# A change to a kernel

A Trainium2 kernel in Tile. Each change is traced through the code before it is run; then its result is given, and at the end why.

## The inputs

From the reference program:

~~~python
D_MODEL = 1024
BATCH = 1
SEQ = 1024
DEPTH = 1
DEC_BATCH = 1
DEC_SEQ = 64
PAST_LEN = 128
CHUNK = 64
PLE_DIM = 256
W_A = D_MODEL
N_BLOCKS_A = 16
BLOCK_A = W_A // N_BLOCKS_A
CONV_W = 4
LRU_C = 8.0
N_HEADS_B = 16
HEAD_DIM = 64
W_B = N_HEADS_B * HEAD_DIM
Q_BLOCK = 128
N_BRANCH = 2
D_IN_TOTAL = 2 * W_A + 4 * W_B + N_HEADS_B + N_BRANCH * D_MODEL
EPS = 1e-6
kernel_name = "hawk_fox_parallel_stream_step"
_drawn_inputs = setup_inputs
def setup_inputs(seed: int = 0) -> dict:
    key = jax.random.key(seed)
    ks = jax.random.split(key, 32)
    f32 = jnp.float32
    nrm = lambda k, shape, s=1.0: (jax.random.normal(k, shape, f32) * s)
    u_a = jax.random.uniform(ks[20], (DEPTH, W_A), f32, minval=0.9, maxval=0.999)
    a0 = u_a ** (1.0 / LRU_C)
    return {
        "x_prompt": nrm(ks[0], (BATCH, SEQ, D_MODEL)),
        "x_sample": nrm(ks[1], (DEC_BATCH, DEC_SEQ, D_MODEL)),
        "p_prompt": nrm(ks[2], (DEPTH, BATCH, SEQ, PLE_DIM)),
        "p_sample": nrm(ks[3], (DEPTH, DEC_BATCH, DEC_SEQ, PLE_DIM)),
        "cache_k": nrm(ks[4], (DEPTH, DEC_BATCH, PAST_LEN, N_HEADS_B, HEAD_DIM)),
        "cache_v": nrm(ks[5], (DEPTH, DEC_BATCH, PAST_LEN, N_HEADS_B, HEAD_DIM)),
        "cache_logf": jax.nn.log_sigmoid(3.0 + nrm(ks[6], (DEPTH, DEC_BATCH, PAST_LEN, N_HEADS_B))),
        "state_h": nrm(ks[7], (DEPTH, DEC_BATCH, W_A), 0.5),
        "state_conv": nrm(ks[8], (DEPTH, DEC_BATCH, CONV_W - 1, W_A)),
        "w_in": nrm(ks[9], (DEPTH, D_MODEL, D_IN_TOTAL), D_MODEL ** -0.5),
        "conv_w": nrm(ks[10], (DEPTH, CONV_W, W_A), 0.5),
        "conv_b": nrm(ks[11], (DEPTH, W_A), 0.01),
        "w_rg_a": nrm(ks[12], (DEPTH, N_BLOCKS_A, BLOCK_A, BLOCK_A), BLOCK_A ** -0.5),
        "b_rg_a": nrm(ks[13], (DEPTH, W_A), 0.01),
        "w_rg_x": nrm(ks[14], (DEPTH, N_BLOCKS_A, BLOCK_A, BLOCK_A), BLOCK_A ** -0.5),
        "b_rg_x": nrm(ks[15], (DEPTH, W_A), 0.01),
        "a_param": jnp.log(a0) - jnp.log1p(-a0),
        "b_f": 3.0 + nrm(ks[16], (DEPTH, N_HEADS_B), 0.5),
        "w_branch": nrm(ks[17], (DEPTH, N_BRANCH, W_A, D_MODEL), W_A ** -0.5),
        "w_o": nrm(ks[18], (DEPTH, D_MODEL, D_MODEL), D_MODEL ** -0.5),
        "g_pre": 1.0 + nrm(ks[19], (DEPTH, D_MODEL), 0.01),
        "g_post": 1.0 + nrm(ks[21], (DEPTH, D_MODEL), 0.01),
        "w_ple_gate": nrm(ks[22], (DEPTH, D_MODEL, D_MODEL), D_MODEL ** -0.5),
        "w_ple_proj": nrm(ks[23], (DEPTH, PLE_DIM, D_MODEL), PLE_DIM ** -0.5),
        "g_ple": 1.0 + nrm(ks[24], (DEPTH, D_MODEL), 0.01),
    }
def setup_inputs(seed=0):
    import zlib
    import numpy as np
    out = dict(_drawn_inputs(seed))
    spreads = {}
    factors = {'cache_logf': 14.419,
     'b_rg_a': 46.096,
     'b_rg_x': 42.548,
     'g_pre': 5.664,
     'g_post': 42.057,
     'g_ple': 64.0,
     'state_conv': 2.946,
     'conv_b': 5.969}
    for name, (base, spread) in spreads.items():
        noise = np.random.default_rng([zlib.crc32(name.encode()), seed]).standard_normal(out[name].shape)
        drawn = base * np.exp(spread * noise) if base else spread * noise
        out[name] = __import__('jax').numpy.asarray(drawn.astype(out[name].dtype))
    for name, factor in factors.items():
        out[name] = (out[name] * factor).astype(out[name].dtype)
    return out
~~~

## The kernel

This version passes the check below. Parts that the changes do not touch are left out, as marked.

~~~python
from collections import deque
import concourse.bass as bass
import concourse.tile as tile
from concourse import mybir
F32 = mybir.dt.float32
F32R = mybir.dt.float32r
AF = mybir.ActivationFunctionType
ALU = mybir.AluOpType
AX = mybir.AxisListType
P = 128
D = 1024
KT = D // P
SEQ = 1024
DEC = 64
T = SEQ + DEC
NBLK = SEQ // P
PAST = 128
NH = 16
HD = 64
NP = NH // 2
PLE = 256
EPS = 1e-6
NEG = -1e30
C_XA, C_GA, C_Q, C_K, C_V, C_GB, C_FL, C_MA, C_MB = (
    0, 1024, 2048, 3072, 4096, 5120, 6144, 6160, 7184)
CH = [(0, 364), (364, 364), (728, 360)]
VCH = [(0, 346), (346, 346), (692, 348)]
W_SC = 1092
GC = 364
LAT_S0, LAT_S1, LAT_T, LAT_V = 2500.0, 3200.0, 2500.0, 1500.0
AHEAD = 4000
WAKE = 32
GA_EARLY = (1, 3, 5)
LN1P = [1.0 / 15, 1.0 / 13, 1.0 / 11, 1.0 / 9, 1.0 / 7, 1.0 / 5, 1.0 / 3]
class Pool:
    def __init__(self, tc, **kw):
        self.guard = tc.tile_pool(**kw)
        self.pool = self.guard.__enter__()
    def tile(self, *a, **kw):
        return self.pool.tile(*a, **kw)
    def close(self):
        self.guard.__exit__(None, None, None)
def hybrid_step(tc, a, o):
    nc = tc.nc
    PSUM = bass.MemoryType.PSUM
    act, dve, pool, pe, sp = nc.scalar, nc.vector, nc.gpsimd, nc.tensor, nc.sync
    def sb(name, bufs=1, side=None):
        kw = {"side": side} if side else {}
        return Pool(tc, name=name, bufs=bufs, reuse_waits="tile", **kw)
    def ps(name, bufs=1):
        return Pool(tc, name=name, bufs=bufs, space=PSUM, reuse_waits="tile")
    def f(ap):
        return ap.bitcast(F32)
    def copy_act(out, in_, scale=1.0):
        act.activation(out=out, in_=in_, func=AF.Copy, scale=scale)
    def sub(eng, out, in0, in1):
        eng.tensor_tensor(out=out, in0=in0, in1=in1, op=ALU.subtract)
    dram = Pool(tc, name="dram", bufs=1, space=bass.MemoryType.DRAM)
    d_rows = dram.tile([NH, 6, SEQ], F32, name="d_rows")
    d_cs = dram.tile([2, NH, PAST + DEC], F32, name="d_cs")
    d_ma = dram.tile([KT, P, T], F32, name="d_ma")
    d_mb = dram.tile([KT, P, T], F32, name="d_mb")
    d_y = dram.tile([NP, P, T], F32, name="d_y")
    d_gb = dram.tile([KT, P, T], F32, name="d_gb")
    d_ga = dram.tile([KT, P, T], F32, name="d_ga")
    d_mix = dram.tile([KT, P, T], F32, name="d_mix")
    cst = sb("cst")
    warm = cst.tile([P, 1], F32, name="warm")
    dve.memset(warm[:, :], 1.0)
    act.activation(out=warm[:, :], in_=warm[:, :], func=AF.Sqrt)
    ident = cst.tile([P, P], F32, name="ident")
# ... lines 72 to 74 left out
    mask = cst.tile([P, P], F32, name="mask")
# ... lines 76 to 78 left out
    mask_s = cst.tile([P, PAST + DEC], F32, name="mask_s")
# ... lines 80 to 84 left out
    head_of = cst.tile([2, P], F32, name="head_of")
# ... lines 86 to 90 left out
    ones = cst.tile([P, PAST + DEC], F32, name="ones")
    pool.memset(ones[:, :], 1.0)
    vt = cst.tile([P, 96], F32, name="vt")
    sp4 = cst.tile([P, KT], F32, name="sp4")
    nsp8 = cst.tile([P, KT], F32, name="nsp8")
    fin = cst.tile([P, 8, KT], F32, name="fin")
    small = sb("small", bufs=2)
    def tiny(n, name, w=1, tag=None):
        return small.tile([P, w], F32, name=name, tag=tag or name)[:n, :]
    def rstd_of(ss, out, scale, tmp=None):
        n = ss.shape[0]
        v, y, t = tmp or [tiny(n, f"r_{c}") for c in "vyt"]
        dve.tensor_scalar(out=v, in0=ss, scalar1=scale, scalar2=EPS, op0=ALU.mult, op1=ALU.add)
        act.activation(out=y, in_=v, func=AF.Sqrt)
        dve.reciprocal(out=y, in_=y)
        dve.tensor_tensor(out=t, in0=y, in1=y, op=ALU.mult)
        dve.tensor_tensor(out=t, in0=t, in1=v, op=ALU.mult)
        dve.tensor_scalar(out=t, in0=t, scalar1=-0.5, scalar2=1.5, op0=ALU.mult, op1=ALU.add)
        dve.tensor_tensor(out=out, in0=y, in1=t, op=ALU.mult)
    def half_log1p_exp_neg_abs(pl, x, w, name):
        e, s, q = (pl.tile([P, w], F32, name=f"{name}_{k}")[:, :] for k in "esq")
# ... lines 112 to 122 left out
    def three(out, ah, al, bh, bl, start, stop):
        pe.matmul(out, ah, bh, start=start, stop=False)
        pe.matmul(out, ah, bl, start=False, stop=False)
        pe.matmul(out, al, bh, start=False, stop=stop)
    def passes(out, pairs):
        for i, ((ah, al), (bh, bl)) in enumerate(pairs):
            three(out, ah, al, bh, bl, i == 0, i == len(pairs) - 1)
    def passes_half(out, pairs):
        n = len(pairs)
        for i, (xhl, (bh, bl)) in enumerate(pairs):
            if i == 0:
                pe.matmul(out, xhl, bh, start=True, stop=False)
            pe.matmul(out[:DEC, :], xhl[:, :DEC], bl, start=False, stop=False)
            if i > 0:
                pe.matmul(out, xhl, bh, start=False, stop=(i == n - 1))
    def panel_steps(pl, wh, wl, xs, evac, chunks=CH):
        for c, (t0, n) in enumerate(chunks):
            acc = pl.tile([P, 512], F32, name="acc", tag="acc")
            for k in range(KT):
                three(acc[:, :n], wh[:, k, :], wl[:, k, :], xs[k][0][:, t0:t0 + n], xs[k][1][:, t0:t0 + n],
                      k == 0, k == KT - 1)
                if k == KT - 1:
                    evac(c, t0, n, acc[:, :n])
                yield
    def run(steps):
        for _ in steps:
            pass
# ... lines 150 to 153 left out
    wpool = sb("wpool", bufs=2)
# ... lines 155 to 167 left out
    def choose():
        if qk_left and may_project[0](qk_left[0]) and len(gates) <= n_gates - 2:
            p = qk_left.popleft()
            ks, qs_ = (w_in[:, c + p * P:c + (p + 1) * P] for c in (C_K, C_Q))
            return [(ks, ("k", p)), (qs_, ("q", p))]
        if gates:
            src, dst = gates.popleft()
            return [(src, ("r", dst))]
        if not qk_left and later:
            return [later.popleft()]
        return []
    def fetch(src, tag):
        raw = wpool.tile([P, KT, P], F32, name="wraw")
        tc.keep_in_program_order(sp.dma_start(raw[:, :, :], src.rearrange("(k p) n -> p k n", p=P)))
        ahead.append([tag, raw, None])
    chosen = deque()
    def look_ahead():
        while len(ahead) < 2:
            if not chosen:
                chosen.extend(choose())
            if not chosen:
                return
            fetch(*chosen.popleft())
    def split_next(eng):
        if ahead and ahead[0][2] is None:
            raw = ahead[0][1]
            wh = wpool.tile([P, KT, P], F32R, name="wh")
            wl = wpool.tile([P, KT, P], F32R, name="wl")
            copy_act(wh[:, :, :], raw[:, :, :])
            sub(eng, wl[:, :, :], raw[:, :, :], f(wh[:, :, :]))
            ahead[0][2] = (wh, wl)
    def panel(eng=None):
        look_ahead()
        if not ahead:
            return None
        split_next(eng or dve)
        tag, _, w = ahead.popleft()
        look_ahead()
        split_next(eng or dve)
        return tag, w
    def spill(dst, t0, n, z):
        s = wpool.tile([P, GC], F32, name="st")
        copy_act(s[:, :n], z)
        act.dma_start(dst[:, t0:t0 + n], s[:, :n])
    mm = ps("mm", bufs=2)
    xpool = sb("xpool")
    XH = [xpool.tile([P, 4, T], F32R, name=f"xh{g}") for g in range(2)]
    XL = [xpool.tile([P, 4, T], F32R, name=f"xl{g}") for g in range(2)]
    xs = [(XH[k // 4][:, k % 4, :], XL[k // 4][:, k % 4, :]) for k in range(KT)]
# ... lines 217 to 220 left out
    fl = flp.tile([P, NBLK + 1, NH], F32, name="fl")
    lp = flp.tile([P, NH], F32, name="lp")
    g_pre = p1.tile([P, D], F32, name="g_pre")
    bf = p1.tile([P, NH], F32, name="bf")
    x_src = [(a["x_prompt"][b * P:(b + 1) * P, :], P, b * P) for b in range(NBLK)]
    x_src.append((a["x_sample"], DEC, SEQ))
    wvh = p1.tile([P, KT, 1040], F32R, name="wvh")
    wvl = p1.tile([P, KT, 1040], F32R, name="wvl")
    wf_raw = p1.tile([P, KT, NH], F32, name="wf_raw")
    xsl = p1.tile([P, KT, P], F32R, name="xsl")
    x_in = []
    x_nm = {}
    def load_x(b):
        src, n, _ = x_src[b]
        t = p1.tile([P, D], F32, name="x_in", tag="x_in", bufs=2)
        sp.dma_start(t[:n, :], src)
        x_in.append(t)
    raws = {}
    def load_wv(k):
        if k in (3, 4):
            raw = wpool.tile([P, KT, P], F32, name="wraw").rearrange("p k n -> p (k n)")
        else:
            raw = p1.tile([P, D], F32, name="wv_raw", tag="wv_raw", bufs=3)
        sp.dma_start(raw[:, :], w_in[k * P:(k + 1) * P, C_V:C_V + D])
        raws[k] = raw
    def split_wv(k):
        raw = raws.pop(k)
        copy_act(wvh[:, k, :D], raw[:, :])
        c = VCH[-1][0] if k else 0
        if k:
            sub(dve, wvl[:, k, :c], raw[:, :c], f(wvh[:, k, :c]))
        sub(pool, wvl[:, k, c:D], raw[:, c:], f(wvh[:, k, c:D]))
    def square_x(b):
        _, n, t0 = x_src[b]
        x = x_in[b]
        xn = p1.tile([P, D], F32, name="xn", tag="xn", bufs=1)
        ss = tiny(n, "ss")
        act.activation(out=xn[:n, :], in_=x[:n, :], func=AF.Square, accum_out=ss)
        x_nm[b] = xn, ss
    def rstd_x(b):
        r = tiny(x_src[b][1], "r_r")
        rstd_of(x_nm[b][1], r, 1.0 / D)
        x_nm[b] = x_nm[b][0], r
    def scale_x(b):
        _, n, _ = x_src[b]
        x = x_in[b]
        xn, r = x_nm[b]
        for c in (slice(0, D // 2), slice(D // 2, D)):
            dve.scalar_tensor_tensor(out=xn[:n, c], in0=x[:n, c], scalar=r, in1=g_pre[:n, c],
                                     op0=ALU.mult, op1=ALU.mult)
        x_nm[b] = xn
    def norm_x(b):
        square_x(b)
        rstd_x(b)
        scale_x(b)
    def turn_x(b):
        _, n, t0 = x_src[b]
        xn = x_nm.pop(b)
        for g in range(2):
            tp = p1t.tile([P, 4, P], F32, name="tp", tag="tp")
# ... lines 281 to 298 left out
    wake = p1t.tile([P, 512], F32, name="wake", tag="tp")
    for _ in range(WAKE):
# ... lines 301 to 320 left out
    vec = p1.tile([96, P], F32, name="vec")
# ... lines 322 to 326 left out
    V_CW, V_CB, V_BA, V_BX, V_AP, V_H0, V_HIST = 0, 32, 40, 48, 56, 64, 72
    pool.memset(fl[:, NBLK, :], 0.0)
    def weights(k, c):
        c0, w = VCH[c]
        return wvh[:, k, c0:c0 + w], wvl[:, k, c0:c0 + w]
    def evac_v(b, c, acc):
        _, n, t0 = x_src[b]
# ... lines 334 to 336 left out
        v_sb = p1.tile([P, VCH[-1][1]], F32, name="v_sb", tag="v_sb", bufs=2)
        copy_act(v_sb[:n, :wv], acc[:n, :wv])
        if b == NBLK:
            lo = p1.tile([DEC, VCH[-1][1]], F32, name="v_lo", tag="v_lo", bufs=1)
# ... lines 341 to 347 left out
    pair = [[p1v.tile([P, 512], F32, name="vacc", tag="vacc") for _ in VCH]]
    pair.append([p1v.tile([P, 512], F32, name="vacc", tag="vacc"),
                 mm.tile([P, 512], F32, name="acc", tag="acc"), mm.tile([P, 512], F32, name="acc", tag="acc")])
    def rows(b, ks):
        for k in ks:
            xh, xl = (t[:, b * P:(b + 1) * P] for t in xs[k])
            for p in range(3):
                for c, (_, w) in enumerate(VCH):
                    wh, wl = weights(k, c)
                    pe.matmul(pair[b][c][:, :w], xl if p == 2 else xh, wl if p == 1 else wh,
                              start=(k == 0 and p == 0), stop=(k == KT - 1 and p == 2))
# ... lines 359 to 374 left out
    for b in range(2, NBLK + 1):
        _, n, t0 = x_src[b]
# ... lines 377 to 380 left out
        for c, (_, w) in enumerate(VCH):
            acc = p1v.tile([P, 512], F32, name="vacc", tag="vacc")
# ... lines 383 to 390 left out
        if b == 2:
            vt_p = p1t.tile([P, 4, P], F32, name="vt_p", tag="tp")
# ... lines 393 to 399 left out
    tri = p1b.tile([P, P], F32, name="tri")
# ... lines 401 to 405 left out
    hl = half_log1p_exp_neg_abs(p1b, fl2, nfl, "ls")
    lf = p1b.tile([P, NBLK + 1, NH], F32, name="lf")
# ... lines 408 to 412 left out
    def gate_panel():
        (_, dst), w = panel()
        run(panel_steps(mm, *w, xs, lambda c, t0, n, z: spill(dst, t0, n, z)))
    gate_panel()
    nb = NBLK * NH
    cum_p = p1t.tile([P, 512], F32, name="cum_p", tag="tp")
    pe.matmul(cum_p[:, :nb], tri[:, :], lf2[:, :nb], start=True, stop=True)
    tot_p = p1v.tile([P, 512], F32, name="tot_p", tag="vacc")
    pe.matmul(tot_p[:, :nb], ones[:, :P], lf2[:, :nb], start=True, stop=True)
    cs_p = p1v.tile([P, 512], F32, name="cs_p", tag="vacc")
    pe.matmul(cs_p[:, :NH], tri[:, :], lp[:, :], start=True, stop=True)
    cs_p2 = p1v.tile([P, 512], F32, name="cs_p2", tag="vacc")
    pe.matmul(cs_p2[:DEC, :NH], ones[:, :DEC], lp[:, :], start=True, stop=False)
    pe.matmul(cs_p2[:DEC, :NH], tri[:DEC, :DEC], lf[:DEC, NBLK, :], start=False, stop=True)
    off = p1b.tile([P, NBLK, NH], F32, name="off")
# ... lines 428 to 430 left out
    cum = p1b.tile([P, NBLK, NH], F32, name="cum")
    cum2 = cum.rearrange("p b h -> p (b h)")
    dve.tensor_tensor(out=cum2, in0=cum_p[:, :nb], in1=off.rearrange("p b h -> p (b h)"), op=ALU.add)
    cs = p1b.tile([P, 2, NH], F32, name="cs")
# ... lines 435 to 437 left out
    for half in range(2):
        ct = p1t.tile([P, 512], F32, name="ct", tag="tp")
        for j in range(4):
            pe.transpose(ct[:NH, j * P:(j + 1) * P], cum[:, half * 4 + j, :], ident[:, :])
        cr = p1b.tile([NH, 6, 512], F32R, name="cr", tag="cr", bufs=2)
# ... lines 443 to 449 left out
    cs_t = p1v.tile([P, 512], F32, name="cs_t", tag="vacc")
    pe.transpose(cs_t[:NH, :PAST], cs[:, 0, :], ident[:, :])
    pe.transpose(cs_t[:NH, PAST:PAST + DEC], cs[:DEC, 1, :], ident[:DEC, :DEC])
    cs_r = p1b.tile([NH, 2, PAST + DEC], F32, name="cs_r")
# ... lines 454 to 458 left out
    neg = p1b.tile([P, KT], F32, name="neg")
# ... lines 460 to 471 left out
    qs = p2.tile([P, P], F32, name="qs")
    pool.memset(qs[:, :], 0.0)
    diag = [tuple(p2.tile([P, 512], F32R, name=f"diag{i}{s}") for s in "hl") for i in range(2)]
# ... lines 475 to 481 left out
    def spent(ns):
        now[0] += ns
    def project_k(p):
        for j in range(2):
            h = 2 * p + j
            t = {n: p2.tile([P, SEQ], F32R, name=n, tag=n, bufs=3) for n in ("q1", "q2", "k1", "k2")}
# ... lines 488 to 490 left out
        k_t[p] = p2.tile([P, T], F32, name="k_t", tag="k_t", bufs=1)
        def evac(c, t0, n, z):
            m = min(n, SEQ - t0)
            copy_act(k_t[p][:, t0:t0 + n], z)
            for j in range(2):
                t, zj = heads[2 * p + j], z[j * HD:(j + 1) * HD, :m]
                copy_act(t["k1"][:HD, t0:t0 + m], zj)
                sub(dve, t["k2"][:HD, t0:t0 + m], zj, f(t["k1"][:HD, t0:t0 + m]))
            if c == len(CH) - 1:
                for j in range(2):
                    t = heads[2 * p + j]
                    sp.dma_start(f(t["k1"][HD:, :]), f(t["k1"][:HD, :]))
        return evac
    def project_q(p):
        def evac(c, t0, n, z):
            m = min(n, SEQ - t0)
            for j in range(2):
                t, zj = heads[2 * p + j], z[j * HD:(j + 1) * HD, :m]
                copy_act(t["q1"][:HD, t0:t0 + m], zj, HD ** -0.5)
                dve.scalar_tensor_tensor(out=t["q1"][HD:, t0:t0 + m], in0=zj, scalar=HD ** -0.5,
                                         in1=f(t["q1"][:HD, t0:t0 + m]), op0=ALU.mult, op1=ALU.subtract)
            if m < n:
                for j in range(2):
                    js = slice(j * HD, (j + 1) * HD)
                    copy_act(qs[js, js], z[js, m:n], HD ** -0.5)
            if c == len(CH) - 1:
                for j in range(2):
                    t = heads[2 * p + j]
                    sp.dma_start(f(t["q2"][:HD, :]), f(t["q1"][:HD, :]))
                qk_at[p] = now[0] + 5000.0
# ... lines 521 to 541 left out
    def load_v(p):
        raw = p2.tile([P, NBLK, P], F32, name="v_raw", tag="v_raw", bufs=1)
        sp.dma_start(raw[:, :, :], o["v_prompt"][:, p * P:(p + 1) * P].rearrange("(b q) d -> q b d", q=P))
        for j in range(2):
            vv = p2.tile([P, NBLK, 2, HD], F32R, name="vv", tag="vv", bufs=3)
            src = raw[:, :, j * HD:(j + 1) * HD]
            pool.tensor_copy(vv[:, :, 0, :], src)
            sub(pool, vv[:, :, 1, :], src, f(vv[:, :, 0, :]))
            heads_v[2 * p + j] = vv
    heads_v = {}
    smp = {}
    def load_sample(p):
        cols = slice(p * P, (p + 1) * P)
        L = PAST + DEC
        t = {n: p2.tile(s, F32, name=n, tag=n, bufs=1) for n, s in
             (("kc", [P, P]), ("vc", [P, P]), ("vn", [DEC, P]), ("ckr", [2, L]), ("cqr", [1, P]))}
        sp.dma_start(t["kc"][:, :], a["cache_k"][:, cols])
        sp.dma_start(t["vc"][:, :], a["cache_v"][:, cols])
        sp.dma_start(t["vn"][:, :], o["v_sample"][:, cols])
        sp.dma_start(t["ckr"][:, :], d_cs[1, 2 * p:2 * p + 2, :])
        sp.dma_start(t["cqr"].rearrange("o (h t) -> o h t", h=2), d_cs[0:1, 2 * p:2 * p + 2, PAST:])
        smp[p] = t
    def scores(h, q2, par, pr):
# ... lines 565 to 569 left out
        s = p2s.tile([P, 1024 if big else 512], F32, name="s2" if big else "s1", tag="s2" if big else "s1")
# ... lines 571 to 596 left out
    def turn(u, g, q2, pr):
        tp = p2t.tile([P, 512], F32, name="tp2", tag="tp2")
# ... lines 599 to 604 left out
        else:
            th = p2.tile([P, 512], F32R, name="th", tag="th", bufs=2)
            tl = p2.tile([P, 512], F32R, name="tl", tag="tl", bufs=2)
# ... lines 608 to 616 left out
    def values(u, g, h, q2):
        vv = heads_v[h]
        if g == 0:
            pvs[u] = p2v.tile([P, 512], F32, name="pv", tag="pv")
# ... lines 621 to 629 left out
        if g == q2:
            lo = p2.tile([HD, 256], F32, name="lo", tag="lo", bufs=1)
            y = p2.tile([HD, 256], F32, name="y", tag="y", bufs=2)
# ... lines 633 to 636 left out
    def keys_out(p, g):
        bs = range(4 * g, min(4 * g + 4, NBLK + 1))
        tp = p2t.tile([P, 512], F32, name="tpk", tag="tp2")
        st = p2.tile([P, 512], F32, name="k_st", tag="k_st", bufs=1)
# ... lines 641 to 652 left out
    LS = PAST + DEC
    def sample_keys(p):
        t = smp[p]
        t["ks"] = p2.tile([P, LS], F32, name="ks", tag="ks", bufs=1)
        tp = p2t.tile([P, 512], F32, name="tps", tag="tp2")
        pe.transpose(tp[:, :P], t["kc"][:, :], ident[:, :])
        spent(109.0)
        copy_act(t["ks"][:, :PAST], tp[:, :P])
        pool.tensor_copy(t["ks"][:, PAST:], k_t[p][:, SEQ:])
    def sample_scores(p):
        t = smp[p]
        s = p2s.tile([P, 512], F32, name="s1", tag="s1")
# ... lines 665 to 672 left out
        pr = t["pr"] = p2.tile([P, LS], F32, name="prs", tag="prs", bufs=1)
# ... lines 674 to 676 left out
    def sample_turn(p):
        t = smp[p]
        pr = t["pr"]
        tp = p2t.tile([P, 512], F32, name="tps2", tag="tp2")
        pe.transpose(tp[:, :P], pr[:, :PAST], ident[:, :])
        pe.transpose(tp[:DEC, P:2 * P], pr[:, PAST:], ident[:, :])
        spent(218.0)
        pt = t["pt"] = p2.tile([P, 2, P], F32, name="pts", tag="pts", bufs=1)
        copy_act(pt[:, 0, :], tp[:, :P])
        copy_act(pt[:DEC, 1, :], tp[:DEC, P:2 * P])
    def sample_values(p):
        t = smp.pop(p)
        pv = p2v.tile([P, 512], F32, name="pvs", tag="pv")
        pe.matmul(pv[:, :P], t["vc"][:, :], t["pt"][:, 0, :], start=True, stop=False)
        pe.matmul(pv[:, :P], t["vn"][:, :], t["pt"][:DEC, 1, :], start=False, stop=True)
        spent(440.0)
        ys = p2.tile([P, DEC], F32, name="ys", tag="ys", bufs=1)
        for j in range(2):
            js = slice(j * HD, (j + 1) * HD)
            dve.tensor_copy(ys[js, :], pv[js, js])
        sp.dma_start(d_y[p][:, SEQ:], ys[:, :])
    units = [(h, q2) for h in range(NH) for q2 in (0, 3, 1, 2)]
    U = len(units)
    UP = 8
# ... lines 701 to 745 left out
    def go(step):
        kind, x, i = step
        if kind == "s":
            h, q2 = units[x]
            big = q2 >= 2
            if i == 0:
                prs[x] = [p2.tile([P, 1024 if big else 512], F32, name="pb" if big else "pm",
# ... lines 753 to 777 left out
        else:
            sample_values(x)
            v_free[0] = now[0] + LAT_V
            if x + 1 < NP:
                load_sample(x + 1)
        if kind in ("t", "ko", "sk", "st"):
            t_free.popleft()
            t_free.append(now[0] + LAT_T)
            due[step] = now[0] + LAT_T
        done.add(step)
    def buffers_free(p):
        return p == 0 or all(x in done for x in (("s", UP * (p - 1) + 3, 1), ("ss", p - 1, 0), ("ko", p - 1, 2)))
    may_project[0] = lambda p: p == 0 or ("s", UP * (p - 1), 0) in done
    load_v(0)
    load_sample(0)
    fill = filler()
    while s_q or t_q or v_q:
        best = None
        for q in (s_q, v_q, t_q):
            if q:
                at = ready(q[0])
                if at is not None and at <= now[0]:
                    best = q
                    break
        if best is not None:
            go(best.popleft())
        elif not next(fill, False):
            at, best = min((r, i) for i, r in ((i, ready(q[0])) for i, q in enumerate((s_q, v_q, t_q)) if q)
                           if r is not None)
            now[0] = max(now[0], at)
    run(fill)
    p2v.close()
    p2t.close()
    p2s.close()
    p2.close()
    mm.close()
    mm = ps("mm8", bufs=8)
    ypool = sb("ypool", side="right")
    ya = [(ypool.tile([P, T], F32R, name=f"yah{k}"), ypool.tile([P, T], F32R, name=f"yal{k}")) for k in range(KT)]
    p3 = sb("p3")
    xps, us, gws = {}, {}, {}
    def cv(v, k):
        return vt[:, v + k:v + k + 1]
    def recur_in(k):
        raw = wpool.tile([P, GC], F32, name="st")[:, :2 * P].rearrange("p (i n) -> p i n", i=2)
        gh = p3.tile([P, 2, P], F32R, name="g_h")
        gl = p3.tile([P, 2, P], F32R, name="g_l")
        pool.memset(raw[:, :, :], 0.0)
        for i, name in enumerate(("w_rg_a", "w_rg_x")):
            for j in range(2):
                js = slice(j * HD, (j + 1) * HD)
                sp.dma_start(raw[js, i, js], a[name][2 * k + j])
        xp = p3.tile([P, W_SC + 3], F32, name="xp")
        pool.memset(xp[:, 0:3], 0.0)
        pool.memset(xp[:, W_SC + 2:W_SC + 3], 0.0)
        hist = vt[:, V_HIST:V_HIST + 24].rearrange("p (j k) -> p j k", k=KT)
        pool.tensor_copy(xp[:, SEQ + 3:SEQ + 6], hist[:, :, k])
        def evac(c, t0, n, z):
            m = min(n, SEQ - t0)
            copy_act(xp[:, t0 + 3:t0 + 3 + m], z[:, :m])
            if m < n:
                copy_act(xp[:, SEQ + 6:SEQ + 6 + DEC], z[:, m:n])
        tag, w = panel()
        assert tag == ("x", k)
        run(panel_steps(mm, *w, xs, evac))
        xps[k] = xp, raw, gh, gl
    def convolve(k):
        xp, raw, gh, gl = xps.pop(k)
        copy_act(gh[:, :, :], raw[:, :, :])
        sub(pool, gl[:, :, :], raw[:, :, :], f(gh[:, :, :]))
        pool.tensor_copy(fin[:, 0:3, k], xp[:, SEQ:SEQ + 3])
        pool.tensor_copy(fin[:, 3:6, k], xp[:, W_SC - 1:W_SC + 2])
        u = p3.tile([P, W_SC], F32, name="u")
        dve.tensor_scalar(out=u[:, :], in0=xp[:, 0:W_SC], scalar1=cv(V_CW, k), scalar2=cv(V_CB, k),
                          op0=ALU.mult, op1=ALU.add)
        for tap in range(1, 4):
            dve.scalar_tensor_tensor(out=u[:, :], in0=xp[:, tap:tap + W_SC], scalar=cv(V_CW + tap * KT, k),
                                     in1=u[:, :], op0=ALU.mult, op1=ALU.add)
        uh = p3.tile([P, W_SC], F32R, name="uh")
        ul = p3.tile([P, W_SC], F32R, name="ul", tag="ul")
        copy_act(uh[:, :], u[:, :])
        sub(dve, ul[:, :], u[:, :], f(uh[:, :]))
        us[k], gws[k] = (u, uh, ul), (gh, gl)
    def recur(k):
        col = slice(k, k + 1)
        (u, uh, ul), (gh, gl) = us.pop(k), gws.pop(k)
        r = p3.tile([P, W_SC], F32, name="r")
        x = p3.tile([P, W_SC], F32, name="x")
        for i, dst, bias in ((1, x, V_BX), (0, r, V_BA)):
            for c in range(3):
                cs_ = slice(c * GC, (c + 1) * GC)
                acc = mm.tile([P, 512], F32, name="gacc", tag="acc")
                three(acc[:, :GC], gh[:, i, :], gl[:, i, :], uh[:, cs_], ul[:, cs_], True, True)
                act.activation(out=dst[:, cs_], in_=acc[:, :GC], func=AF.Sigmoid, bias=cv(bias, k))
        e = p3.tile([P, W_SC], F32, name="e")
        act.activation(out=e[:, :], in_=r[:, :], func=AF.Exp, scale=nsp8[:, col])
        act.activation(out=r[:, :], in_=r[:, :], func=AF.Tanh, scale=sp4[:, col])
        pool.tensor_tensor(out=x[:, :], in0=x[:, :], in1=u[:, :], op=ALU.mult)
        q = p3.tile([P, W_SC], F32, name="q")
        act.activation(out=q[:, :], in_=r[:, :], func=AF.Sqrt)
        dve.scalar_tensor_tensor(out=r[:, :], in0=e[:, :], scalar=1.0, in1=r[:, :], op0=ALU.add, op1=ALU.mult)
        dve.tensor_scalar(out=r[:, :], in0=r[:, :], scalar1=-1.0, scalar2=1.0, op0=ALU.mult, op1=ALU.add)
        dve.scalar_tensor_tensor(out=q[:, :], in0=e[:, :], scalar=1.0, in1=q[:, :], op0=ALU.add, op1=ALU.mult)
        dve.tensor_tensor(out=x[:, :], in0=x[:, :], in1=q[:, :], op=ALU.mult)
        pool.memset(r[:, SEQ:SEQ + 3], 0.0)
        pool.tensor_copy(x[:, SEQ + 2:SEQ + 3], cv(V_H0, k))
        dve.tensor_tensor_scan(out=e[:, :], data0=r[:, :], data1=x[:, :], initial=0.0, op0=ALU.mult, op1=ALU.add)
        pool.tensor_copy(fin[:, 6, col], e[:, SEQ - 1:SEQ])
        pool.tensor_copy(fin[:, 7, col], e[:, W_SC - 2:W_SC - 1])
        states[k] = e
    states, silus = {}, {}
    def own_gate(k):
        sg = silus[k] = p3.tile([P, T], F32, name="sg")
        def evac(c, t0, n, z):
            c_ = slice(t0, t0 + n)
            act.activation(out=sg[:, c_], in_=z, func=AF.Sigmoid)
            dve.tensor_tensor(out=sg[:, c_], in0=z, in1=sg[:, c_], op=ALU.mult)
        if k in GA_EARLY:
            sp.dma_start(sg[:, :], d_ga[k])
            for t0, n in CH:
                s = wpool.tile([P, GC], F32, name="st")
                act.activation(out=s[:, :n], in_=sg[:, t0:t0 + n], func=AF.Sigmoid)
                dve.tensor_tensor(out=sg[:, t0:t0 + n], in0=s[:, :n], in1=sg[:, t0:t0 + n], op=ALU.mult)
            return
        tag, w = panel()
        assert tag == ("g", k)
        run(panel_steps(mm, *w, xs, evac))
    def recur_out(k):
        e, sg = states.pop(k), silus.pop(k)
        dve.tensor_tensor(out=sg[:, :SEQ], in0=e[:, :SEQ], in1=sg[:, :SEQ], op=ALU.mult)
        dve.tensor_tensor(out=sg[:, SEQ:], in0=e[:, SEQ + 3:SEQ + 3 + DEC], in1=sg[:, SEQ:], op=ALU.mult)
        copy_act(ya[k][0][:, :], sg[:, :])
        sub(dve, ya[k][1][:, :], sg[:, :], f(ya[k][0][:, :]))
    class Held:
        def __init__(self, want, xs):
            got, self.w = panel()
            assert got == want
            self.xs = xs
            self.accs = [mm.tile([P, 512], F32, name="held", tag="acc") for _ in CH]
        def part(self, ks, evac=None):
            for c, (t0, n) in enumerate(CH):
                for k in ks:
                    three(self.accs[c][:, :n], self.w[0][:, k, :], self.w[1][:, k, :],
                          self.xs[k][0][:, t0:t0 + n], self.xs[k][1][:, t0:t0 + n], k == 0, k == KT - 1)
                if evac:
                    evac(c, t0, n, self.accs[c][:, :n])
    recur_in(0)
    convolve(0)
    for k in range(KT - 1):
        recur_in(k + 1)
        with tc.high_priority(AHEAD):
            convolve(k + 1)
        with tc.high_priority(AHEAD):
            recur(k)
        own_gate(k)
        recur_out(k)
    k = KT - 1
    own_gate(k)
    with tc.high_priority(AHEAD):
        recur(k)
    recur_out(k)
    first = [Held(("a", 0), ya)]
    first[0].part(range(k))
    first.append(Held(("a", 1), ya))
    first[1].part(range(k))
    p3.close()
    xpool.close()
    ybpool = sb("ybpool")
    yb = [tuple(ybpool.tile([P, T], F32R, name=f"yb{i}{k}") for i in "hl") for k in range(KT)]
    p4 = sb("p4", bufs=2)
    def branch_b(k):
        t = p4.tile([P, T], F32, name="yb_in")
        z = p4.tile([P, T], F32, name="gb_in")
        s = p4.tile([P, T], F32, name="gb_s", bufs=1)
        sp.dma_start(t[:, :], d_y[k])
        sp.dma_start(z[:, :], d_gb[k])
        act.activation(out=s[:, :], in_=z[:, :], func=AF.Sigmoid)
        pool.tensor_tensor(out=t[:, :], in0=t[:, :], in1=z[:, :], op=ALU.mult)
        dve.tensor_tensor(out=t[:, :], in0=t[:, :], in1=s[:, :], op=ALU.mult)
        h, l = yb[k]
        copy_act(h[:, :], t[:, :])
        sub(dve, l[:, :], t[:, :], f(h[:, :]))
    def gate_in(pl, src):
        g = pl.tile([P, T], F32, name="gate", tag="gate", bufs=2)
        sp.dma_start(g[:, :], src)
        act.activation(out=g[:, :], in_=g[:, :], func=AF.Sigmoid)
        return g
    g_next = gate_in(p4, d_ma[0])
    for of in range(KT):
# ... lines 967 to 969 left out
        def evac_a(c, t0, n, z):
            s = wpool.tile([P, GC], F32, name="st")
            dve.tensor_tensor(out=s[:, :n], in0=z, in1=g[:, t0:t0 + n], op=ALU.mult)
            sp.dma_start(d_mix[of][:, t0:t0 + n], s[:, :n])
        if of < 2:
            first[of].part([KT - 1], evac_a)
        else:
            tag, w = panel()
            assert tag == ("a", of)
            run(panel_steps(mm, *w, ya, evac_a))
        branch_b(of)
        if of == 2:
            ft_p = mm.tile([P, 512], F32, name="ft_p", tag="acc")
            pe.transpose(ft_p[:64, :P], fin.rearrange("p s k -> p (s k)"), ident[:, :])
            ft = p4.tile([64, P], F32, name="ft", bufs=1)
            dve.tensor_copy(ft[:, :], ft_p[:64, :P])
            at = 0
            for name, n in (("conv_prompt", 24), ("conv_sample", 24), ("h_prompt", 8), ("h_sample", 8)):
                sp.dma_start(o[name], ft[at:at + n, :])
                at += n
    p4.close()
    ypool.close()
    NQ = 4
    QW = D // NQ
    wq0 = sb("wq0", side="right")
    mxpool = sb("mxpool", side="right")
    p5 = sb("p5")
    mix = [tuple(mxpool.tile([P, T], F32R, name=f"mx{i}{of}") for i in "hl") for of in range(KT)]
    def mix_in(of):
        g = gate_in(p5, d_mb[of])
        m = p5.tile([P, T], F32, name="ma_in", tag="ma_in", bufs=2)
        sp.dma_start(m[:, :], d_mix[of])
        return g, m
    def quarter(pl, raws, src, q):
        wh = pl.tile([P, KT, QW], F32R, name="wqh", tag="wqh")
        wl = pl.tile([P, KT, QW], F32R, name="wql", tag="wql")
        for i in range(2):
            ks_ = slice(4 * i, 4 * i + 4)
            raw = raws.tile([P, KT, P], F32, name="wraw", tag="wraw", bufs=2).rearrange("p (k a) n -> p k (a n)", a=2)
            sp.dma_start(raw, src[4 * i * P:(4 * i + 4) * P, q * QW:(q + 1) * QW].rearrange("(k p) n -> p k n", p=P))
            copy_act(wh[:, ks_, :], raw)
            sub(dve, wl[:, ks_, :], raw, f(wh[:, ks_, :]))
        return wh, wl
    m_next = mix_in(0)
    wo = []
    for of in range(KT):
# ... lines 1016 to 1018 left out
        def evac_b(c, t0, n, z):
            s = wpool.tile([P, GC], F32, name="st")
            c_ = slice(t0, t0 + n)
            dve.tensor_tensor(out=s[:, :n], in0=z, in1=g[:, c_], op=ALU.mult)
            dve.tensor_tensor(out=s[:, :n], in0=s[:, :n], in1=ma_[:, c_], op=ALU.add)
            copy_act(mix[of][0][:, c_], s[:, :n])
            sub(dve, mix[of][1][:, c_], s[:, :n], f(mix[of][0][:, c_]))
        tag, w = panel()
        assert tag == ("b", of)
# ... lines 1028 to 1038 left out
    hs = [hpool.tile([P, D], F32, name=f"h{b}") for b in range(NBLK + 1)]
    ssq = hpool.tile([P, NBLK + 1, NQ], F32, name="ssq")
    pool.memset(ssq[DEC:, NBLK, :], 1.0)
    rs6 = hpool.tile([P, 4, NBLK + 1], F32, name="rs6")
    g_post = hpool.tile([P, D], F32, name="g_post")
    sp.dma_start(g_post[:, :], a["g_post"].partition_broadcast(P))
    wo.append(quarter(wq, p6, a["w_o"], 1))
    mxs = p6.tile([P, KT, P], F32R, name="mxs")
# ... lines 1047 to 1051 left out
    def load_pin(b):
        _, n, t0 = x_src[b]
        pin = pins[b] = tpool.tile([P, PLE], F32, name="pe_in", tag="pe_in", bufs=2)
        sp.dma_start(pin[:n, :], a["p_prompt"][t0:t0 + n, :] if b < NBLK else a["p_sample"])
    def turn_h(b, pl, psum):
        n = x_src[b][1]
        pin = pins.pop(b)
        th = pl.tile([P, 10, P], F32R, name="hth", tag="hth")
        tl = pl.tile([P, 10, P], F32R, name="htl", tag="htl")
        for g in range(3):
            ks_ = range(4 * g, min(4 * g + 4, 10))
            tp = psum.tile([P, 4, P], F32, name="tp7", tag="acc")
# ... lines 1064 to 1073 left out
    def rstd_post(b0, b1):
        v, y, t, r = (rs6[:, i, b0:b1] for i in range(4))
        dve.tensor_reduce(out=r, in_=ssq[:, b0:b1, :], axis=AX.X, op=ALU.add)
        rstd_of(r, r, 1.0 / D, (v, y, t))
    x_res = {}
    def load_res(b, pl):
        src, n, _ = x_src[b]
        x = x_res[b] = pl.tile([P, D], F32, name="x6", tag="x6")
        sp.dma_start(x[:n, :], src)
    def post_norm(b):
        n = x_src[b][1]
        hb, x = hs[b][:n, :], x_res.pop(b)
        dve.scalar_tensor_tensor(out=hb, in0=hb, scalar=rs6[:n, 3, b:b + 1], in1=g_post[:n, :],
                                 op0=ALU.mult, op1=ALU.mult)
        dve.tensor_tensor(out=hb, in0=hb, in1=x[:n, :], op=ALU.add)
# ... lines 1089 to 1092 left out
    for q in range(NQ):
# ... lines 1094 to 1102 left out
        for b in range(NBLK + 1):
            _, n, t0 = x_src[b]
            acc = mm.tile([P, 512], F32, name="acc6", tag="acc")
# ... lines 1106 to 1110 left out
            else:
                passes_half(acc[:, :QW], [(mxs[:, k, :], pairs[k]) for k in range(KT)])
                lo = p6.tile([DEC, QW], F32, name="lo6")
                copy_act(lo[:, :], acc[DEC:, :QW])
                dve.tensor_tensor(out=hs[b][:n, qc], in0=acc[:n, :QW], in1=lo[:, :], op=ALU.add)
            jk = p6.tile([P, QW], F32, name="junk", tag="junk", bufs=1)
# ... lines 1117 to 1131 left out
    pr_raw = p7.tile([P, 2, D], F32, name="pr_raw", bufs=1)
    wph = p7.tile([P, 2, D], F32R, name="wph", bufs=1)
    wpl = p7.tile([P, 2, D], F32R, name="wpl", bufs=1)
# ... lines 1135 to 1138 left out
    g_ple = p7.tile([P, D], F32, name="g_ple", bufs=1)
    sp.dma_start(g_ple[:, :], a["g_ple"].partition_broadcast(P))
    load_res(B7[3], p7)
    def product(b, acc, k0, pairs):
        th, tl = ops[b]
        _, n, _ = x_src[b]
        if n == P:
            passes(acc, [((th[:, k0 + k, :], tl[:, k0 + k, :]), w) for k, w in enumerate(pairs)])
            return acc
        passes_half(acc, [(th[:, k0 + k, :], w) for k, w in enumerate(pairs)])
        lo = p7.tile([DEC, QW], F32, name="lo7")
        copy_act(lo[:, :], acc[DEC:, :])
        dve.tensor_tensor(out=lo[:, :], in0=acc[:n, :], in1=lo[:, :], op=ALU.add)
        return lo
    def gate_q(b, ple, q):
        n = x_src[b][1]
        acc = mm.tile([P, 512], F32, name="acc7", tag="acc")
        z = product(b, acc[:, :QW], 0, [(wg[q][0][:, k, :], wg[q][1][:, k, :]) for k in range(KT)])
        act.activation(out=ple[:n, q * QW:(q + 1) * QW], in_=z[:n, :], func=AF.Sigmoid)
    def proj_q(b, ple, q):
        n = x_src[b][1]
        qc = slice(q * QW, (q + 1) * QW)
        acc = mm.tile([P, 512], F32, name="acc7p", tag="acc")
        z = product(b, acc[:, :QW], KT, [(wph[:, k, qc], wpl[:, k, qc]) for k in range(2)])
        return lambda: dve.tensor_tensor(out=ple[:n, qc], in0=z[:n, :], in1=ple[:n, qc], op=ALU.mult)
    def y_out(b):
        _, n, t0 = x_src[b]
        return o["y_prompt"][t0:t0 + n, :] if b < NBLK else o["y_sample"]
    def finish(b, ple):
        n = x_src[b][1]
        pb = ple[:n, :]
        for q in range(NQ):
            proj_q(b, ple, q)()
        jk = p7.tile([P, D], F32, name="junk7", bufs=1)
        ss, r = tiny(n, "ss"), tiny(n, "r_r")
        act.activation(out=jk[:n, :], in_=pb, func=AF.Square, accum_out=ss)
        rstd_of(ss, r, 1.0 / D)
        dve.scalar_tensor_tensor(out=pb, in0=pb, scalar=r, in1=g_ple[:n, :], op0=ALU.mult, op1=ALU.mult)
        dve.tensor_tensor(out=pb, in0=pb, in1=hs[b][:n, :], op=ALU.add)
        sp.dma_start(y_out(b), pb)
    ples = [None] * len(B7)
    for i7, b in enumerate(B7[:-1]):
        ples[i7] = p7.tile([P, D], F32, name="ple")
# ... lines 1182 to 1195 left out
    ple = p7.tile([P, D], F32, name="ple")
    pg = p7.tile([P, D], F32, name="junk7", bufs=1)
    ss4 = p7.tile([P, NQ], F32, name="ss4")
    times = [proj_q(b, ple, q) for q in range(NQ)]
    for q in range(NQ):
# ... lines 1201 to 1204 left out
        sq = p7.tile([P, QW], F32, name="lo7s", bufs=1)
# ... lines 1206 to 1225 left out
_VIEWS = {
# ... lines 1227 to 1233 left out
_OUTS = [
# ... lines 1235 to 1242 left out
def kernel(**inputs):
# ... lines 1244 to 1247 left out
    arrays, ins, outs = {}, {}, {}
    for name, shape in _VIEWS.items():
        x = _np.ascontiguousarray(inputs[name]).reshape(shape)
        arrays[f"in_{name}"] = x
        ins[name] = nc.dram_tensor(f"in_{name}", shape, mybir.dt.from_np(x.dtype), kind="ExternalInput").ap()
    for name, shape, _ in _OUTS:
        outs[name] = nc.dram_tensor(f"out_{name}", shape, F32, kind="ExternalOutput").ap()
# ... lines 1255 to 1259 left out
~~~

## The check

Each version is built for the chip and then run in the instruction-level simulator with its race detector on. The run must end, and the outputs must be finite and agree with the reference within bounds. A version can fail by a data race, a semaphore race, a deadlock, NaN or inf, wrong values, a read of memory that it has not written, or a refusal by the build. The simulator fills memory that was never written with NaN and refuses most reads of bytes that still belong to an earlier tile. Tile gives a tile its slot at its first write; tiles of one tag take their slots in the order in which the code first writes them, while other ready work may be reordered; a deadlock over slots is found when the kernel is built.

## Change 1, to the kernel above

~~~diff
--- before.py
+++ after.py
@@ -813,11 +813,21 @@
     mm.close()
     mm = ps("mm8", bufs=8)
     ypool = sb("ypool", side="right")
-    ya = [(ypool.tile([P, T], F32R, name=f"yah{k}"), ypool.tile([P, T], F32R, name=f"yal{k}")) for k in range(KT)]
+    def room_y(pl, k):
+        return tuple(pl.tile([P, T if k < 5 or (k, i) == (5, "h") else W_SC], F32R, name=f"ya{i}{k}") for i in "hl")
+    ya = [room_y(ypool, k) for k in range(5)]
+    early = sb("early", side="right")
+    lent = {n: early.tile([P, T if n == "sg" else W_SC], F32, name=f"{n}_e") for n in ("sg", "q", "u", "e", "x", "r")}
     p3 = sb("p3")
-    xps, us, gws = {}, {}, {}
+    xps, us, gws, sig, eq, silus, outs = {}, {}, {}, {}, {}, {}, {}
     def cv(v, k):
         return vt[:, v + k:v + k + 1]
+    lent_k = (1, 3, 5)
+    held = []
+    def room(name, k):
+        t = lent[name] if k in lent_k else p3.tile([P, T if name == "sg" else W_SC], F32, name=name)
+        held.append(t)
+        return t[:, :]
     def recur_in(k):
         raw = wpool.tile([P, GC], F32, name="st")[:, :2 * P].rearrange("p (i n) -> p i n", i=2)
         gh = p3.tile([P, 2, P], F32R, name="g_h")
@@ -839,75 +849,96 @@
                 copy_act(xp[:, SEQ + 6:SEQ + 6 + DEC], z[:, m:n])
         tag, w = panel()
         assert tag == ("x", k)
-        run(panel_steps(mm, *w, xs, evac))
         xps[k] = xp, raw, gh, gl
+        return panel_steps(mm, *w, xs, evac)
+    def chunk(steps):
+        for _ in range(KT):
+            next(steps)
     def convolve(k):
         xp, raw, gh, gl = xps.pop(k)
         copy_act(gh[:, :, :], raw[:, :, :])
         sub(pool, gl[:, :, :], raw[:, :, :], f(gh[:, :, :]))
         pool.tensor_copy(fin[:, 0:3, k], xp[:, SEQ:SEQ + 3])
         pool.tensor_copy(fin[:, 3:6, k], xp[:, W_SC - 1:W_SC + 2])
-        u = p3.tile([P, W_SC], F32, name="u")
-        dve.tensor_scalar(out=u[:, :], in0=xp[:, 0:W_SC], scalar1=cv(V_CW, k), scalar2=cv(V_CB, k),
+        u = room("u", k)
+        dve.tensor_scalar(out=u, in0=xp[:, 0:W_SC], scalar1=cv(V_CW, k), scalar2=cv(V_CB, k),
                           op0=ALU.mult, op1=ALU.add)
         for tap in range(1, 4):
-            dve.scalar_tensor_tensor(out=u[:, :], in0=xp[:, tap:tap + W_SC], scalar=cv(V_CW + tap * KT, k),
-                                     in1=u[:, :], op0=ALU.mult, op1=ALU.add)
+            dve.scalar_tensor_tensor(out=u, in0=xp[:, tap:tap + W_SC], scalar=cv(V_CW + tap * KT, k),
+                                     in1=u, op0=ALU.mult, op1=ALU.add)
+        us[k], gws[k] = u, (gh, gl)
+    def split_u(k):
+        u = us[k]
         uh = p3.tile([P, W_SC], F32R, name="uh")
         ul = p3.tile([P, W_SC], F32R, name="ul", tag="ul")
-        copy_act(uh[:, :], u[:, :])
-        sub(dve, ul[:, :], u[:, :], f(uh[:, :]))
-        us[k], gws[k] = (u, uh, ul), (gh, gl)
-    def recur(k):
-        col = slice(k, k + 1)
+        copy_act(uh[:, :], u)
+        sub(dve, ul[:, :], u, f(uh[:, :]))
+        us[k] = u, uh, ul
+    def gate(k):
         (u, uh, ul), (gh, gl) = us.pop(k), gws.pop(k)
-        r = p3.tile([P, W_SC], F32, name="r")
-        x = p3.tile([P, W_SC], F32, name="x")
+        x, r = room("x", k), room("r", k)
         for i, dst, bias in ((1, x, V_BX), (0, r, V_BA)):
             for c in range(3):
                 cs_ = slice(c * GC, (c + 1) * GC)
                 acc = mm.tile([P, 512], F32, name="gacc", tag="acc")
                 three(acc[:, :GC], gh[:, i, :], gl[:, i, :], uh[:, cs_], ul[:, cs_], True, True)
                 act.activation(out=dst[:, cs_], in_=acc[:, :GC], func=AF.Sigmoid, bias=cv(bias, k))
-        e = p3.tile([P, W_SC], F32, name="e")
-        act.activation(out=e[:, :], in_=r[:, :], func=AF.Exp, scale=nsp8[:, col])
-        act.activation(out=r[:, :], in_=r[:, :], func=AF.Tanh, scale=sp4[:, col])
-        pool.tensor_tensor(out=x[:, :], in0=x[:, :], in1=u[:, :], op=ALU.mult)
-        q = p3.tile([P, W_SC], F32, name="q")
-        act.activation(out=q[:, :], in_=r[:, :], func=AF.Sqrt)
-        dve.scalar_tensor_tensor(out=r[:, :], in0=e[:, :], scalar=1.0, in1=r[:, :], op0=ALU.add, op1=ALU.mult)
-        dve.tensor_scalar(out=r[:, :], in0=r[:, :], scalar1=-1.0, scalar2=1.0, op0=ALU.mult, op1=ALU.add)
-        dve.scalar_tensor_tensor(out=q[:, :], in0=e[:, :], scalar=1.0, in1=q[:, :], op0=ALU.add, op1=ALU.mult)
-        dve.tensor_tensor(out=x[:, :], in0=x[:, :], in1=q[:, :], op=ALU.mult)
+        pool.tensor_tensor(out=x, in0=x, in1=u, op=ALU.mult)
+        sig[k] = x, r
+    def decay(k):
+        x, r = sig[k]
+        col = slice(k, k + 1)
+        e = room("e", k)
+        act.activation(out=e, in_=r, func=AF.Exp, scale=nsp8[:, col])
+        act.activation(out=r, in_=r, func=AF.Tanh, scale=sp4[:, col])
+        eq[k] = e
+    def root(k):
+        q = room("q", k)
+        act.activation(out=q, in_=sig[k][1], func=AF.Sqrt)
+        eq[k] = eq[k], q
+    def state(k):
+        col = slice(k, k + 1)
+        (x, r), (e, q) = sig.pop(k), eq.pop(k)
+        dve.scalar_tensor_tensor(out=r, in0=e, scalar=1.0, in1=r, op0=ALU.add, op1=ALU.mult)
+        dve.tensor_scalar(out=r, in0=r, scalar1=-1.0, scalar2=1.0, op0=ALU.mult, op1=ALU.add)
+        dve.scalar_tensor_tensor(out=q, in0=e, scalar=1.0, in1=q, op0=ALU.add, op1=ALU.mult)
+        dve.tensor_tensor(out=x, in0=x, in1=q, op=ALU.mult)
         pool.memset(r[:, SEQ:SEQ + 3], 0.0)
         pool.tensor_copy(x[:, SEQ + 2:SEQ + 3], cv(V_H0, k))
-        dve.tensor_tensor_scan(out=e[:, :], data0=r[:, :], data1=x[:, :], initial=0.0, op0=ALU.mult, op1=ALU.add)
+        dve.tensor_tensor_scan(out=e, data0=r, data1=x, initial=0.0, op0=ALU.mult, op1=ALU.add)
         pool.tensor_copy(fin[:, 6, col], e[:, SEQ - 1:SEQ])
         pool.tensor_copy(fin[:, 7, col], e[:, W_SC - 2:W_SC - 1])
-        states[k] = e
-    states, silus = {}, {}
+        silus[k] = silus[k], r, e
+        if k != KT - 2:
+            output(k)
+    def output(k):
+        sg, r, e = silus.pop(k)
+        y = outs[k] = sg if k not in lent_k else r if k < 5 else p3.tile([P, W_SC + 3], F32, name="xp")[:, :W_SC]
+        eng = dve if k == KT - 1 else pool
+        eng.tensor_tensor(out=y[:, :SEQ], in0=e[:, :SEQ], in1=sg[:, :SEQ], op=ALU.mult)
+        eng.tensor_tensor(out=y[:, SEQ:T], in0=e[:, SEQ + 3:SEQ + 3 + DEC], in1=sg[:, SEQ:T], op=ALU.mult)
+    def split_y(k):
+        y = outs.pop(k)[:, :T]
+        copy_act(ya[k][0][:, :T], y)
+        sub(dve, ya[k][1][:, :T], y, f(ya[k][0][:, :T]))
     def own_gate(k):
-        sg = silus[k] = p3.tile([P, T], F32, name="sg")
+        sg = silus[k] = room("sg", k)
         def evac(c, t0, n, z):
             c_ = slice(t0, t0 + n)
             act.activation(out=sg[:, c_], in_=z, func=AF.Sigmoid)
             dve.tensor_tensor(out=sg[:, c_], in0=z, in1=sg[:, c_], op=ALU.mult)
         if k in GA_EARLY:
-            sp.dma_start(sg[:, :], d_ga[k])
-            for t0, n in CH:
-                s = wpool.tile([P, GC], F32, name="st")
-                act.activation(out=s[:, :n], in_=sg[:, t0:t0 + n], func=AF.Sigmoid)
-                dve.tensor_tensor(out=sg[:, t0:t0 + n], in0=s[:, :n], in1=sg[:, t0:t0 + n], op=ALU.mult)
-            return
+            sp.dma_start(sg[:, :T], d_ga[k])
+            return None
         tag, w = panel()
         assert tag == ("g", k)
-        run(panel_steps(mm, *w, xs, evac))
-    def recur_out(k):
-        e, sg = states.pop(k), silus.pop(k)
-        dve.tensor_tensor(out=sg[:, :SEQ], in0=e[:, :SEQ], in1=sg[:, :SEQ], op=ALU.mult)
-        dve.tensor_tensor(out=sg[:, SEQ:], in0=e[:, SEQ + 3:SEQ + 3 + DEC], in1=sg[:, SEQ:], op=ALU.mult)
-        copy_act(ya[k][0][:, :], sg[:, :])
-        sub(dve, ya[k][1][:, :], sg[:, :], f(ya[k][0][:, :]))
+        return panel_steps(mm, *w, xs, evac)
+    def early_gate(k):
+        sg = silus[k]
+        for t0, n in CH:
+            s = wpool.tile([P, GC], F32, name="st")
+            act.activation(out=s[:, :n], in_=sg[:, t0:t0 + n], func=AF.Sigmoid)
+            dve.tensor_tensor(out=sg[:, t0:t0 + n], in0=s[:, :n], in1=sg[:, t0:t0 + n], op=ALU.mult)
     class Held:
         def __init__(self, want, xs):
             got, self.w = panel()
@@ -921,22 +952,73 @@
                           self.xs[k][0][:, t0:t0 + n], self.xs[k][1][:, t0:t0 + n], k == 0, k == KT - 1)
                 if evac:
                     evac(c, t0, n, self.accs[c][:, :n])
-    recur_in(0)
+    seq = tc.manual_schedule(engines={act.engine, dve.engine})
+    seq.__enter__()
+    run(recur_in(0))
+    xa = recur_in(1)
     convolve(0)
-    for k in range(KT - 1):
-        recur_in(k + 1)
-        with tc.high_priority(AHEAD):
-            convolve(k + 1)
-        with tc.high_priority(AHEAD):
-            recur(k)
-        own_gate(k)
-        recur_out(k)
+    split_u(0)
+    run(xa)
+    for k in range(0, KT - 2, 2):
+        gate(k)
+        convolve(k + 1)
+        if k:
+            split_y(k - 2)
+        ga = own_gate(k)
+        chunk(ga)
+        split_u(k + 1)
+        chunk(ga)
+        if k:
+            state(k - 1)
+        run(ga)
+        own_gate(k + 1)
+        xa = recur_in(k + 2)
+        chunk(xa)
+        chunk(xa)
+        if k:
+            split_y(k - 1)
+        run(xa)
+        gate(k + 1)
+        convolve(k + 2)
+        early_gate(k + 1)
+        xa = recur_in(k + 3)
+        decay(k)
+        chunk(xa)
+        split_u(k + 2)
+        decay(k + 1)
+        chunk(xa)
+        root(k)
+        root(k + 1)
+        state(k)
+        run(xa)
     k = KT - 1
-    own_gate(k)
-    with tc.high_priority(AHEAD):
-        recur(k)
-    recur_out(k)
+    gate(k - 1)
+    convolve(k)
+    decay(k - 1)
+    root(k - 1)
+    split_y(k - 3)
+    ga = own_gate(k - 1)
+    chunk(ga)
+    split_u(k)
+    state(k - 1)
+    run(ga)
+    output(k - 1)
+    gate(k)
+    state(k - 2)
+    early.close()
+    late = sb("late", side="right")
+    ya += [room_y(late, i) for i in range(5, KT)]
+    split_y(k - 1)
+    ga = own_gate(k)
+    decay(k)
+    root(k)
+    chunk(ga)
+    split_y(k - 2)
+    run(ga)
     first = [Held(("a", 0), ya)]
+    state(k)
+    split_y(k)
+    seq.__exit__(None, None, None)
     first[0].part(range(k))
     first.append(Held(("a", 1), ya))
     first[1].part(range(k))
@@ -988,6 +1070,7 @@
                 sp.dma_start(o[name], ft[at:at + n, :])
                 at += n
     p4.close()
+    late.close()
     ypool.close()
     NQ = 4
     QW = D // NQ
~~~

### Trace

1. The hunks in diff order.
 - Hunk 1: `ya` is built by `room_y`, with five pairs in `ypool` now. Pool `early` (right side) holds six `lent` tiles, and `room` picks a lent tile for k in (1, 3, 5), else a `p3` tile.
 - Hunk 2: `recur_in` returns its generator. `convolve` loses the uh/ul split to `split_u`. `recur` becomes `gate`, `decay`, `root`, `state`. `recur_out` becomes `output` and `split_y`. `own_gate` returns a generator or None, and `early_gate` is split off.
 - Hunk 3: ACT and DVE are put in code order by `tc.manual_schedule`; the loop goes by pairs; `early` closes and `late` opens for `ya[5..7]`.
 - Hunk 4: `late.close()` before `ypool.close()`.

2. Space, per partition. T*4 = 4352 and W_SC*4 = 4368 (4384 padded to 32).
 - Old `ya`: 16*4352 = 69632. New: 10*4352 = 43520, plus `early` 4352 + 5*4384 = 26272, total 69792. Growth is 160 bytes.
 - `p3`: 2*1024 + 4384 (xp) + 7*4384 + 4352 = 41472, as before.
 - `wpool`: 2*(3*4096 + 1472) = 27520. `xpool`: 4*17408 = 69632.
 - `cst`, printed tiles only: 3808. `small`, five printed tags: 320.
 - Sum: 212544. The Trainium skill's SBUF page gives about 208 KiB as usable, so about 300 bytes remain, less whatever tags the left-out lines (softmax among them) put in `small` or `cst`. That part is not visible. The printed total fits, narrowly.

3. `late` against `early`. `room_y` gives T for (5,"h") and W_SC for the other five of k = 5..7, so one tile of 4352 and five of 4368, exactly the lent set. The right-hand stack is ypool, early closed, late opened, late closed, ypool closed: last in, first out. Later, `late` with ybpool and p4 sums to about 202 KB and fits.

4. Does the panel order still match the asserts? Old requests: x0 x1 g0 x2 x3 g2 x4 x5 g4 x6 x7 g6 g7 a0 a1 (gates 1, 3, 5 come from `d_ga`). New: x0, x1; k=0: g0, x2, x3; k=2: g2, x4, x5; k=4: g4, x6, x7; tail g6, g7, a0, a1. They are identical, so `assert tag == ...` holds.

5. Could `split_next` on the now ordered ACT wait for something behind it? `panel()` for X writes `wh` (2 slots) over the weights of X-1, so every matmul of X-1, and the evacuations they need, must come earlier. Every generator is exhausted by `run(xa)` or `run(ga)` before the next panel call. `Held(("a", 0))` overwrites g7, already run. `Held(("a", 1))` would overwrite a0, whose last part is far later, but it stands after `seq.__exit__`, where work may be reordered as before. No cycle.

6. `chunk` does eight `next` calls. The evacuation precedes the eighth yield, so each chunk is whole. Two chunks and `run(xa)` make three. `own_gate(k + 1)` returns None for 1, 3, 5 and nobody iterates it.

7. Tag `xp`, one slot. `xa = recur_in(1)` comes before `convolve(0)`, and its Pool `memset(xp[:, 0:3])` is xp1's first write while xp0 is still to be read by `convolve(0)`, partly on Pool (`fin[:, 0:3, k]`). Does this lock? Pool is not in `engines={act.engine, dve.engine}`, so the blocked memset can be passed by ready Pool work. On ACT and DVE the first xp1 access is the evacuation in `run(xa)`, after `convolve(0)` and `split_u(0)`. Later trips have `convolve(k + 1)` before `recur_in(k + 2)` and `convolve(k + 2)` before `recur_in(k + 3)`. The inversion happens once and resolves.

8. Tag `st`, two slots. raw0 and raw1 take both; `convolve(0)` frees one. In a trip, raw(k+2) is consumed by `convolve(k + 2)` before `early_gate(k + 1)` takes three tiles; raw(k+3) follows and is consumed by the next trip's `convolve` before any other `st` tile. In `early_gate` the third tile waits on the first multiply, which DVE has earlier in order.

9. `g_h`, `uh`, `u`. First writes of g_h come in `convolve`, each after the previous `gate`: gate(0)/convolve(1), gate(1)/convolve(2), gate(6)/convolve(7). `split_u(k + 1)` follows `gate(k)`. `u` of k+2 overwrites `u` of k, last read by Pool in `gate(k)`. For lent u, 3 over 1 comes after `gate(1)`.

10. Even trips in `p3`, k=2. x and r go over those of 0: `state(0)` ended the trip before. sg: `split_y(0)` precedes `own_gate(2)`. e and q: `state(0)` has also called `output(0)`, so e is read before `decay(2)`. All orders run forwards.

11. Odd trips in lent tiles, k+1=3 after 1. `state(1)` comes in trip 2 after the first g2 chunk; `output(1)` writes `r` from e and sg; then the `d_ga[3]` DMA overwrites sg, tracked on the same tile. `split_y(1)` reads r before `gate(3)` rewrites it. `decay(3)` and `root(3)` overwrite e and q after `state(1)`. Each later access has its predecessor earlier in code.

12. Tail. `state(6)` stores silus without output; `output(6)` follows `run(ga)`, so sg6 is complete. `gate(7)` takes p3 x and r after `state(6)`. `state(5)` calls `output(5)`, whose y is a fresh xp tile, after convolve(7) freed xp7; both column ranges up to T are written and `split_y` reads only `[:, :T]`. Then `early` closes. `split_y(6)` writes late bytes, waiting on the lent readers (DVE scan, Pool output), all earlier in code. `own_gate(7)` takes sg after `split_y(6)`; `decay(7)` takes e after `output(6)`. `state(7)` runs output on DVE, then `split_y(7)`. All eight pairs have writers before their matmul reads, `ya[5]` from `split_y(k - 2)`.

13. Values. Exp reads r before Tanh overwrites it; Sqrt reads the tanh; `state` keeps the old arithmetic. `x*u` moved to `gate`, after x's sigmoids. Pool operands are all SBUF, so the PSUM ban is not met, and PSUM evacuations stay on ACT and DVE. With eight `acc` slots, the three held tiles of a0 leave five.

14. Left out: `later`'s construction, softmax's tags, and what `manual_schedule` does inside; these are not guessed at. No fault follows from printed lines. The riskiest new access is `split_y(6)` writing into bytes of the lent tiles, closed by `state(k - 2)` before `early.close()` with tile-wise reuse waits. The expected result is a pass; the remaining doubt is space, with at most about 300 bytes left, then a slot deadlock around xp1.

Verdict before the run: it passes the check (chance of passing: 77 in 100).

### Result

The version passed the check.

## Why change 1 passed

A near version read memory that it had not written, or went out of bounds:

~~~text
RuntimeError: Attempt to read data for sbuf tensor sg_11757 (id: 1652) accessed memory that's potentially conflicting with
  - sg_11336 (line 40, 
~~~

From that version to this one:

~~~diff
--- before.py
+++ after.py
@@ -909,5 +909,9 @@
         pool.tensor_copy(fin[:, 6, col], e[:, SEQ - 1:SEQ])
         pool.tensor_copy(fin[:, 7, col], e[:, W_SC - 2:W_SC - 1])
-        sg = silus.pop(k)
+        silus[k] = silus[k], r, e
+        if k != KT - 2:
+            output(k)
+    def output(k):
+        sg, r, e = silus.pop(k)
         y = outs[k] = sg if k not in lent_k else r if k < 5 else p3.tile([P, W_SC + 3], F32, name="xp")[:, :W_SC]
         eng = dve if k == KT - 1 else pool
@@ -999,4 +1003,5 @@
     state(k - 1)
     run(ga)
+    output(k - 1)
     gate(k)
     state(k - 2)
~~~

The easiest place to break was the output for k = 6. In the tail, `state(k - 1)` with k = 7 stands after one `chunk(ga)` of `own_gate(k - 1)` and before `run(ga)`. One chunk evacuates columns 0 to 363 of `sg`; the other 724 of its 1088 columns are written only in `run(ga)`.

In the near version `state` itself popped `silus` and multiplied `e` by `sg[:, :SEQ]` and `sg[:, SEQ:T]`, so in code order the read came before the evacuations of the last two chunks. Its message fits: the read of `sg_11757` meets bytes still belonging to `sg_11336`, likely the k = 4 tile in the one slot of tag `sg`.

The passing version stores `silus[k] = silus[k], r, e`, skips the call by `if k != KT - 2:`, and calls `output(k - 1)` after `run(ga)`. Other trips need no such line: `state(k)` for 0, 2, 4 follows the gate's `run(ga)`; the lent gates are finished by `early_gate`; and `state(7)` follows its `run(ga)`.

The deciding rule, that bytes of an earlier tile may not be read, comes from the check's description and the message; the order comes from the code.

On a chip. No chip run of this version is shown, and a pass in the simulator leaves that open.

The trace in hindsight. Step 12 decided it: "`output(6)` follows `run(ga)`, so sg6 is complete", which is the line the near version lacked. Step 14 ranked the bytes lent to `late` as the riskiest access; the near run shows the `sg` read failed instead.

One false detail. Step 11: "`state(1)` comes in trip 2 after the first g2 chunk". The code has `chunk(ga)`, `split_u(k + 1)`, `chunk(ga)`, then `state(k - 1)`, so two chunks precede it; the closure stands.

The space total of the printed tiles recounts to 212544, leaving about 300 bytes, less the left-out tags. The pass settles for this build the doubts about space and about the early xp1 memset. Step 7 leaned on an assumption about how `manual_schedule` treats Pool; steps 2 and 14 admit left-out tags.

To carry over. When a panel's evacuations are split into chunks and other stages are placed between them, check for each reader of the evacuated tile that the last chunk whose columns it reads stands before it in the code, the tail trip included.
